# A change to a kernel

A Trainium2 kernel in raw Bass. Each change is traced through the code before it is run; then its result is given, and at the end why.

## The inputs

From the reference program:

~~~python
D_MODEL = 1024
BATCH = 1
SEQ = 256
DEPTH = 2
CHUNK = 64
EPS = 1e-6
ROPE_BASE = 10000.0
RET_HEADS = 4
RET_DIM = 128
RET_VDIM = 128
ATT_HEADS = 8
ATT_DIM = 64
ATT_LEFT_CHUNKS = 8
REL_CLIP = 128
REL_SIZE = CHUNK - 1 + REL_CLIP + 1
SB_HEADS = 16
SB_DIM = 64
SB_BLOCK = 128
N_EXPERTS = 16
N_GROUPS = 4
TOP_K = 2
D_EXPERT = 512
N_EVEN = (DEPTH + 1) // 2
N_ODD = DEPTH // 2
RET_W = RET_HEADS * RET_DIM
RET_VW = RET_HEADS * RET_VDIM
ATT_W = ATT_HEADS * ATT_DIM
EVEN_IN = 2 * RET_W + 2 * RET_VW + 3 * ATT_W
EVEN_MIX = RET_VW + ATT_W
EVEN_SPLITS = (RET_W, 2 * RET_W, 2 * RET_W + RET_VW, 2 * RET_W + 2 * RET_VW,
               2 * RET_W + 2 * RET_VW + ATT_W, 2 * RET_W + 2 * RET_VW + 2 * ATT_W)
SB_W = SB_HEADS * SB_DIM
ODD_IN = 3 * SB_W
HEAD_DIM = 64
N_A_LAYERS = DEPTH // 2
N_B_LAYERS = DEPTH - N_A_LAYERS
MEM_LEN = 256
MEM_HEADS = 4
MEM_W = MEM_HEADS * HEAD_DIM
RWKV_HEADS = (D_MODEL - MEM_W) // HEAD_DIM
RWKV_W = RWKV_HEADS * HEAD_DIM
BLOCK = 128
def setup_inputs(seed=0):
    out = dict(first_inputs(seed))
    for name, value in second_inputs(seed + 1).items():
        if name != "x":
            out[name + "_2"] = value
    return out
def setup_inputs(seed=0):
    import zlib
    import numpy as np
    out = dict(_drawn_inputs(seed))
    spreads = {}
    factors = {'att_q_norm_g': 8.0,
     'att_k_norm_g': 3.64,
     'ffn_pre_norm_2': 4.765,
     'mix_norm_2': 3.517,
     'ffn_post_norm_2': 5.769,
     'mem_norm_2': 8.0,
     'mem_q_norm_2': 8.0,
     'mem_k_norm_2': 8.0,
     'a_w_up_2': 5.368,
     'a_a0_2': 3.176,
     'a_kk_scale_2': 64.0,
     'a_k_a_2': 6.016,
     'a_lnx_g_2': 52.633,
     'a_lnx_b_2': 64.0,
     'b_q_norm_2': 8.0,
     'kv_norm_2': 22.355,
     'kv_k_norm_2': 21.697,
     'rel_bias_2': 17.36}
    for name, (base, spread) in spreads.items():
        noise = np.random.default_rng([zlib.crc32(name.encode()), seed]).standard_normal(out[name].shape)
        drawn = base * np.exp(spread * noise) if base else spread * noise
        out[name] = __import__('jax').numpy.asarray(drawn.astype(out[name].dtype))
    for name, factor in factors.items():
        out[name] = (out[name] * factor).astype(out[name].dtype)
    return out
~~~

## The kernel

This version passes the check below. Parts that the changes do not touch are left out, as marked.

~~~python
from contextlib import ExitStack
import math
import numpy as np
import concourse.bass as bass
from concourse import mybir
F32 = mybir.dt.float32
F32R = mybir.dt.float32r
BF16 = mybir.dt.bfloat16
U32 = mybir.dt.uint32
I32 = mybir.dt.int32
ALU = mybir.AluOpType
ACT = mybir.ActivationFunctionType
AX = mybir.AxisListType
P = 128
T = 256
NT = T // P
D = 1024
KD = D // P
# ... lines 19 to 21 left out
RAW, EXTRA = 3, 3
PIECE = 2048
# ... lines 24 to 30 left out
NE = 16
# ... lines 32 to 41 stand in the diff
    + [("down", FFN_CHUNKS - 1)]
# ... lines 43 to 47 left out
ADA_ROWS = [(0, 1), (2,), (3, 4), (5,)]
ADA_ORDER = [(s, i, t, j) for s, js in enumerate(ADA_ROWS) for t in range(KD) for i, j in enumerate(js)]
ADA_ENDS = [sum(KD * len(js) for js in ADA_ROWS[:s + 1]) for s in range(len(ADA_ROWS))]
# ... lines 51 to 55 left out
def constants():
# ... lines 57 to 63 stand in the diff
    keep = np.concatenate([
# ... lines 65 to 104 left out
class Plan:
    def __init__(self):
        self.pieces = []
        self.held = [None] * (RAW + EXTRA)
        self.loads = [0] * (RAW + EXTRA)
        self.slot = 0
        self.ada_order = []
        self.gemms = {}
# ... lines 113 to 122 stand in the diff
            self.slot = (s + 1) % RAW
    def rwkv(self):
        self.pieces.append(dict(kind="rwkv", what=0, slot=0, after=[self.held[0], self.held[1]], landed=0))
        self.held[0] = self.held[1] = ("rwkv_over", 1)
        self.slot = 2
# ... lines 128 to 130 left out
    def gemm(self, name, width, deep=KD, feat=(), between=()):
        g = dict(base=self.gemm_chunks, n=-(-width // 512), width=width, pieces=[], parts=[], split=self.split, deep=deep)
        between = list(between)
        for c in range(g["n"]):
# ... lines 135 to 137 left out
            parts = [(lo, cols, k0, ks) for lo in range(0, w, cols) for k0 in range(0, deep, ks)]
# ... lines 139 to 152 left out
    def swiglu(self, name, n):
        first = len(self.pieces)
        self.swi[name] = dict(base=self.swi_chunks, n=n, first=first, no=len(self.ffn), split=self.split,
                              pieces=list(range(first, first + 3 * n)))
        for kind, c in FFN_ORDER:
            self.split += 1
# ... lines 159 to 186 stand in the diff
    p = Plan()
    for row in range(KD):
# ... lines 189 to 198 stand in the diff
    p.gemm("a_out", D)
# ... lines 200 to 206 left out
PL = plan()
STAGES = {**PL.gemms, **PL.swi}
NORMS = ["n_mem", "n_even", "n_moe0", "n_odd", "n_moe1", "n_pre0", "n_mix0", "n_post0", "n_kv", "n_mix1", "n_post1"]
SHIFTED = ["n_even", "n_moe0", "n_odd", "n_moe1"]
# ... lines 211 to 216 left out
HT, XN, PROJ, ROWS, WORK = 0, 2048, 4096, 11264, 15360
POOL = 24576
X_STEPS = {"even_out": "resid", "moe0": "halves", "odd_out": "resid", "moe1": "halves", "pre0": "tokens",
           "a_out": "resid", "post0": "tokens", "pre1": "tokens", "b_out": "resid", "post1": "tokens"}
X_PIECES = {"resid": 2, "halves": 3, "tokens": 3}
X_BASE = {nm: sum(X_PIECES[k] for k in list(X_STEPS.values())[:i]) for i, nm in enumerate(X_STEPS)}
X_NEW = {nm: i + 1 for i, nm in enumerate(X_STEPS)}
NORM_OF = {"n_moe0": "even_out", "n_odd": "moe0", "n_moe1": "odd_out", "n_pre0": "moe1", "n_mix0": "pre0",
# ... lines 225 to 229 left out
    src = NORM_OF[nm]
    kind, at, new = X_STEPS[src], X_BASE[src], ("x_new", X_NEW[src])
# ... lines 232 to 245 left out
JOB_BASE = {"att": 0, "mem0": 8, "mem1": 12, "dil": 16}
def build(nc, a, out):
    ctx = ExitStack()
    with ctx:
# ... lines 250 to 252 left out
        def sem(name):
            if name not in sems:
                sems[name] = ctx.enter_context(nc.semaphore(name))
            return sems[name]
        scratch_bias = nc.dram_tensor("bias_rows", [20, 512], F32, kind="Internal").ap()
# ... lines 258 to 260 left out
        w_lo = sb("w_lo", [P, RAW, PIECE], F32R)
        h_both = sb("h_both", [P, 2, KD, T], F32R)
        h_hi, h_lo = h_both[:, 0], h_both[:, 1]
# ... lines 264 to 279 left out
        psum = ctx.enter_context(nc.psum_tensor("psum", [P, 8, 512], F32))
        def bank(b, n=1):
            return psum[:, b, :] if n == 1 else psum[:, b:b + n, :].rearrange("p b n -> p (b n)")
        def view(off, *dims):
            n = int(np.prod(dims))
            v = pool[:, off:off + n]
            if len(dims) == 2:
                return v.rearrange("p (a b) -> p a b", a=dims[0])
            if len(dims) == 3:
                return v.rearrange("p (a b c) -> p a b c", a=dims[0], b=dims[1])
            return v
# ... lines 291 to 295 left out
        ident = K["ident"]
# ... lines 297 to 300 left out
        grow = [[view(ROWS + 2048 * l + 1024 * j, D) for j in range(2)] for l in range(2)]
        def piece(n):
            s = PL.pieces[n]["slot"]
            return ring[:, s * PIECE:(s + 1) * PIECE] if s < RAW else view(PROJ + PIECE * (s - RAW), PIECE)
# ... lines 305 to 345 left out
        for nm, first, last in (("n_pre0", 4, 3), ("n_post0", 4, None), ("n_post1", 4, None), ("n_odd", None, 3), ("n_mix0", None, 3),
                                ("n_mix1", None, 3)):
# ... lines 348 to 388 left out
        comb_b = view(WORK, 4, T)
# ... lines 390 to 397 stand in the diff
        hid = [view(WORK + 4096, 2, HC), view(WORK + 4608, 2, HC)]
        comb_t = view(WORK + 5120, T)[0:NE, :]
# ... lines 400 to 427 left out
        gate = view(HT, NT, 768)
# ... lines 429 to 433 left out
        turn = pool[:, ROWS + 1536:ROWS + 3840].rearrange("p (w c n) -> p w c n", w=2, c=3)
# ... lines 435 to 541 left out
        def _(sp):
# ... lines 543 to 555 left out
            def static_piece(n):
# ... lines 557 to 570 left out
                elif kind == "rwkv":
                    for m, (o, src) in enumerate((
# ... lines 573 to 575 left out
                        rows = rwkv_par[64:P] if m == 1 else rwkv_par[0:src.shape[0]]
# ... lines 577 to 580 left out
            def moe(name):
                m, layer = PL.swi[name], int(name[-1])
                sp.wait_ge(sem("order"), layer + 1)
                group = [sp.value_load(order_i[0:1, 0:1], min_val=0, max_val=3)]
                for n in range(m["first"], m["first"] + 6 * NE):
                    if n == m["first"] + 3:
                        group += [sp.value_load(order_i[0:1, r:r + 1], min_val=0, max_val=3) for r in range(1, 4)]
                    pc = PL.pieces[n]
                    kind, (_, c, half) = pc["kind"], pc["what"]
# ... lines 590 to 596 stand in the diff
                    else:
                        w = a[{"egate": "exp_w_gate", "eup": "exp_w_up"}[kind]][layer, 4 * group[1 + c // 4] + c % 4]
                        load(n, w.rearrange("(k p) n -> p k n", p=P)[:, 4 * half:4 * half + 4, :], 4)
            n = 0
            while n < len(PL.pieces):
                kind, what = PL.pieces[n]["kind"], PL.pieces[n]["what"]
# ... lines 603 to 716 left out
            pl.wait_ge(sem("w_used"), PL.done_at[PL.gemms["b_q"]["base"]])
# ... lines 718 to 724 left out
        def flat(v):
            return v if len(v.shape) == 2 else v.rearrange("p a b -> p (a b)")
# ... lines 727 to 761 left out
        def _(pe):
# ... lines 763 to 835 left out
                        pe.wait_ge(sem("w_lo"), g["split"] + n + 1)
# ... lines 837 to 860 left out
                        m.then_inc(sem("w_used"), 1)
# ... lines 862 to 869 left out
                    pe.wait_ge(sem("w_lo"), U0 + n + 1)
# ... lines 871 to 886 left out
                    m.then_inc(sem("w_used"), 1)
                def down(c):
                    n, end = FFN_AT["down", c], c == FFN_CHUNKS - 1
                    pe.wait_ge(sem("w_lo"), U0 + n + 1)
# ... lines 891 to 903 left out
                    m.then_inc(sem("w_used"), 1)
# ... lines 905 to 945 left out
                            pe.wait_ge(sem("mod_rows_in"), 1)
# ... lines 947 to 990 left out
            def gate_row_1(s, b):
                pe.wait_ge(sem("ada1_used"), ADA_ENDS[s])
                pe.wait_ge(sem("ada_b_in"), 64 if s == 1 else 96)
                for h in range(2):
                    m = pe.matmul(bank(b + h), K["ones"], ada_sums[s][:, 512 * h:512 * h + 512], start=True, stop=True)
                m.then_inc(sem("mod_rows"), 1)
# ... lines 997 to 1118 left out
            def moe(nm):
# ... lines 1120 to 1128 left out
                        pe.wait_ge(sem("w_lo"), U0 + n + 1)
# ... lines 1130 to 1137 left out
                        pe.wait_ge(sem("w_lo"), U0 + 1)
# ... lines 1139 to 1142 left out
                        m.then_inc(sem("w_used"), 1)
# ... lines 1144 to 1150 left out
                    m.then_inc(sem("w_used"), 1)
                def wide_down(c):
                    n = at["down", c, 0]
                    pe.wait_ge(sem("w_lo"), U0 + n + 1)
                    pe.wait_ge(sem("hid_ready"), G0 + c + 2)
                    if layer == 0 and c == 0:
                        pe.wait_ge(sem("mod_rows_in"), 2)
                    wh, wl = halves(n, D)
                    hh, hl = hid_hi[:, c % 2], hid_lo[:, c % 2]
                    for f in range(2):
                        for t in range(NT):
                            ts = slice(P * t, P * t + P)
                            for h in range(2):
                                o, hs = bank(2 * t + h), slice(512 * h, 512 * h + 512)
                                last = c == WIDE - 1 and f == 1
                                pe.matmul(o, hh[:, f, ts], wh[:, f, hs], start=c == 0 and f == 0, stop=False)
# ... lines 1167 to 1177 stand in the diff
                    m.then_inc(sem("gathered"), 1)
                pe.wait_ge(sem("h_split_lo"), SPLIT_BASE["n_" + nm] + 4)
# ... lines 1180 to 1191 stand in the diff
                    for t in range(NT):
                        m = pe.matmul(bank(7)[:, T + 4 * r:T + 4 * r + 4], sel[:, t, P * r:P * r + P],
                                      comb_tok[:, NE * t + 4 * r + 4:NE * t + 4 * r + 8], start=t == 0, stop=t == NT - 1)
# ... lines 1195 to 1219 stand in the diff
                        pe.wait_ge(sem("hid_ready"), G0 + i + 1)
                    for half in range(2):
                        n = at[kind, e, half]
                        pe.wait_ge(sem("w_lo"), U0 + n + 1)
# ... lines 1224 to 1230 left out
                        m.then_inc(sem("w_used"), 1)
                def turn(e):
                    pe.wait_ge(sem("weighted"), SPARSE * layer + e + 1)
                    if e == 0:
                        pe.wait_ge(sem("wide_in"), layer + 1)
                    else:
                        pe.wait_ge(sem("hid_ready"), G0 + WIDE + e + 1)
                    for f in range(4):
# ... lines 1239 to 1248 stand in the diff
                        wh, wl = halves(n, D)
                        for f in range(2):
# ... lines 1251 to 1257 stand in the diff
                                m = pe.matmul(o, hl, wh[:, f, hs], start=False, stop=last)
# ... lines 1259 to 1271 stand in the diff
                        turn(e - 1)
                    expert_up("eup", e)
                    if e > 0:
                        expert_down(e - 1)
# ... lines 1276 to 1295 stand in the diff
            moe("moe0")
            norm("n_odd")
            def scores(s):
# ... lines 1299 to 1302 left out
                for j in range(NT):
                    for e in range(2):
                        rows, cols = slice(64 * e, 64 * e + 64), slice(P * j, T)
# ... lines 1306 to 1650 left out
        def _(act):
            done = [0]
            def step(ins):
                done[0] += 1
                ins.then_inc(sem("act_step"), 1)
                act.wait_ge(sem("act_step"), done[0])
# ... lines 1657 to 1748 left out
                        act.wait_ge(sem("w_used"), PL.done_at[G])
# ... lines 1750 to 1804 left out
                act.wait_ge(sem(f"landed{pc['slot']}"), pc["landed"] + 64 * turn)
                if not isinstance(n, int) or s["split"] + n > 2:
                    act.wait_ge(sem("w_used"), s["split"] + n - 2)
# ... lines 1808 to 1822 left out
                    act.wait_ge(sem("w_used"), U0 + FFN_AT[kind, c] + 1)
# ... lines 1824 to 1867 left out
            def row_moved(n, b):
                act.wait_ge(sem("mod_rows"), n)
                act.activation(grow[1][n - 3], bank(b, 2), ACT.Copy).then_inc(sem("mod_rows_in"), 1)
# ... lines 1871 to 1904 left out
                    act.activation(grow[0][0], bank(6, 2), ACT.Copy).then_inc(sem("mod_rows_in"), 1)
# ... lines 1906 to 1918 left out
            def router(layer):
                act.wait_ge(sem("router_ps"), layer + 1)
                act.activation(rt_sc, bank(4)[:, 0:2 * NE], ACT.Sigmoid).then_inc(sem("router_sig"), 1)
                if layer == 0:
# ... lines 1923 to 1934 stand in the diff
                    gain, shift = NGAIN[norm_nm][:, k:k + 1], NSHIFT[norm_nm][:, k:k + 1]
# ... lines 1936 to 1945 stand in the diff
                    if c == 0:
                        split(3)
                        act.wait_ge(sem("sel_T_ps"), 2 * layer + 1)
# ... lines 1949 to 1968 stand in the diff
                    act.activation(flat(hid_hi[:, e % 2]), bank(2), ACT.Copy).then_inc(sem("hid_round"), 1)
                slots(0)
                slots(1)
                for e in range(SPARSE):
# ... lines 1973 to 1980 stand in the diff
                    act.wait_ge(sem("hid_ready"), G0 + WIDE + min(e, 1))
# ... lines 1982 to 1988 stand in the diff
            router(0)
            moe("moe0", "n_moe0")
# ... lines 1991 to 2164 left out
        def _(dve):
            done = [0]
            def step(ins):
                done[0] += 1
                ins.then_inc(sem("dve_step"), 1)
                dve.wait_ge(sem("dve_step"), done[0])
# ... lines 2171 to 2246 left out
                        dve.wait_ge(sem("w_used"), PL.done_at[G])
# ... lines 2248 to 2282 left out
                                    dve.wait_ge(sem("w_used"), PL.done_at[G])
# ... lines 2284 to 2366 left out
                dve.tensor_tensor(w_lo[:, slot, :], piece(s["pieces"][r]), w_hi[:, slot, :].bitcast(F32),
                                  ALU.subtract).then_inc(sem("w_lo"), 1)
# ... lines 2369 to 2423 left out
                        dve.wait_ge(sem("w_used"), U0 + 3 * FFN_CHUNKS)
# ... lines 2425 to 2441 left out
                dve.wait_ge(sem(f"landed{PL.pieces[no]['slot']}"), PL.pieces[no]["landed"])
# ... lines 2443 to 2449 left out
            def ada_part(n):
                s, i, t, j = ADA_ORDER[n]
                buf = ADA_BUF[n]
                dve.wait_ge(sem(f"ada1_landed{buf}"), ADA_LANDED[n])
                part = ada_sums[s][:, D * i:D * i + D]
                if t > 0:
                    dve.wait_ge(sem("ada1_used"), n + 1 - len(ADA_ROWS[s]))
                elif len(ADA_ROWS[s]) == 1:
                    dve.wait_ge(sem("ada_b_in"), 64 if s == 1 else 96)
                if t == 0 and len(ADA_ROWS[s]) == 2:
                    dve.tensor_scalar(part, ada_in(n), csilu[:, 0:1], None, ALU.mult).then_inc(sem("ada1_used"), 1)
                else:
                    dve.scalar_tensor_tensor(out=part, in0=ada_in(n), scalar=csilu[:, t:t + 1], in1=part,
                                             op0=ALU.mult, op1=ALU.add).then_inc(sem("ada1_used"), 1)
# ... lines 2464 to 2547 left out
            dve.wait_ge(sem("mod_rows_in"), 1)
# ... lines 2549 to 2557 left out
            def router(layer):
# ... lines 2559 to 2601 left out
                dve.tensor_copy(order_i[:, :], order_f).then_inc(sem("order"), 1)
# ... lines 2603 to 2614 left out
                place, place_own, place_tok = small[:, 256:264], small[:, 264:272], small[:, 272:274]
# ... lines 2616 to 2624 left out
                dve.tensor_copy(comb_t, bank(5)[0:NE, 0:T]).then_inc(sem("comb_T"), 1)
                step(dve.tensor_tensor(place[:, 4:8], place[:, 4:8], sums[:, 0:4], ALU.add))
                step(dve.tensor_tensor(place_own, place, gpick, ALU.mult))
# ... lines 2628 to 2647 stand in the diff
                    dve.wait_ge(sem("w_used"), U0 + at["up", c, 0] + 1)
                    h = hid[c % 2]
# ... lines 2650 to 2656 stand in the diff
                    dve.tensor_copy(flat(hid_hi[:, c % 2]), flat(h)).then_inc(sem("hid_round"), 1)
# ... lines 2658 to 2660 left out
                def gathered(k):
                    dve.wait_ge(sem("gathered"), 8 * layer + k + 1)
                    gain, shift = NGAIN[norm_nm][:, k:k + 1], NSHIFT[norm_nm][:, k:k + 1]
                    dve.tensor_scalar(slots_a[:, k, :], bank(7)[:, 0:T], gain, shift, ALU.mult, ALU.add)
                    dve.tensor_scalar(slots_b[:, k, :], bank(7)[:, T:T + P], gain, shift, ALU.mult, ALU.add)\
                       .then_inc(sem("side_dve"), 1)
# ... lines 2667 to 2674 stand in the diff
                    split(n)
                    if n > 0:
                        ada_parts(0, n - 1)
# ... lines 2678 to 2698 stand in the diff
                        split(n + 5)
# ... lines 2700 to 2703 left out
                def turned(e):
                    i = WIDE + e
                    dve.wait_ge(sem("hid_round"), G0 + i + 1)
                    dve.tensor_tensor(flat(hid_lo[:, e % 2]), bank(2), flat(hid_hi[:, e % 2]).bitcast(F32), ALU.subtract)\
# ... lines 2708 to 2714 stand in the diff
                    dve.wait_ge(sem("scatter_ps"), 8 * layer + u + 1)
                    dve.tensor_tensor(x[:, t, cols], x[:, t, cols], bank((0, 1, 3, 0)[u]), ALU.add)\
                       .then_inc(sem("scattered"), 1)
                for e in range(SPARSE):
# ... lines 2719 to 2721 left out
                    if e == 0:
                        if layer == 1:
                            dve.wait_ge(sem("mod_rows_in"), 4)
                        dve.wait_ge(sem("w_used"), U0 + at["down", WIDE - 1, 0] + 1)
# ... lines 2726 to 2728 left out
                    if e == 3:
                        dve.wait_ge(sem("wide_in"), layer + 1)
                        for t in range(NT):
                            step(dve.tensor_tensor(x[:, t, :], x[:, t, :], y_slots[t], ALU.add))
                    if layer == 0 and e == MOD_AT + 1:
# ... lines 2734 to 2742 stand in the diff
                    split(n + 5)
                    dve.wait_ge(sem("silu_done"), G0 + WIDE + e + 2)
# ... lines 2745 to 2764 stand in the diff
                    for t in range(NT):
                        dve.wait_ge(sem("scatter_ps"), 8 * layer + 2 * h + t + 5)
# ... lines 2767 to 2812 left out
            dve.wait_ge(sem("mod_rows_in"), 3)
# ... lines 2814 to 3023 left out
~~~

## The check

Each version is built for the chip and then run in the instruction-level simulator with its race detector on. The run must end, and the outputs must be finite and agree with the reference within bounds. A version can fail by a data race, a semaphore race, a deadlock, NaN or inf, wrong values, a read of memory that it has not written, or a refusal by the build. The simulator fills memory that was never written with NaN and refuses most reads of bytes that still belong to an earlier tile.

## Change 1, to the kernel above

~~~diff
--- before.py
+++ after.py
@@ -32,10 +32,16 @@
 DFF = 2816
 HC = 256
 WIDE = 2 * 512 // HC * 2
-SPARSE = 12
+SPARSE = 8
 MOE_STEPS = WIDE + SPARSE
+MOE_SPLIT = 3 * WIDE + 6 * SPARSE
+PAIR_FROM = 3
+PAIR_ORDER = [(kind, q, j) for kind, q in (("pgate", 0), ("pup", 0), ("pgate", 1), ("pup", 1), ("pdown", 0), ("pdown", 1))
+              for j in range(4)]
+PAIR_AFTER = {("up", 3): 3, ("down", 2): 2, ("gate", 4): 2, ("up", 4): 1, ("gate", 5): 2, ("up", 5): 2, ("down", 4): 2,
+              ("gate", 6): 2, ("down", 5): 3, ("gate", 7): 3, ("up", 7): 2}
 MOD_AT = 1
-ROW_AT = 6
+ROW_AT = 3
 FFN_CHUNKS = DFF // HC
 BESIDE = 3
 FFN_ORDER = [("gate", 0), ("up", 0)] + [p for c in range(1, FFN_CHUNKS) for p in (("gate", c), ("up", c), ("down", c - 1))]\
@@ -57,7 +63,7 @@
     f = np.float32
     i = np.arange(P)
     rank, member = np.repeat(np.arange(4), 4), np.tile(np.arange(4), 4)
-    route = np.repeat(np.concatenate([np.arange(P), rank, member]).reshape(1, -1), P, 0).astype(f)
+    route = np.repeat(np.concatenate([np.arange(P), rank, member, np.arange(P) % 64]).reshape(1, -1), P, 0).astype(f)
     jj, tt = i[:, None], i[None, :]
     lower = np.array([[float(j < e) for j in range(4)] for e in range(4)]).reshape(1, 16)
     centred = np.eye(P) - ((i[:, None] // 64) == (i[None, :] // 64)) / 64.0
@@ -113,10 +119,10 @@
         self.done_at = []
         self.swi = {}
         self.ffn = []
-        self.gemm_chunks = self.swi_chunks = self.split = 0
-    def add(self, kind, what, free, slot=None):
+        self.gemm_chunks = self.swi_chunks = self.split = self.paired = 0
+    def add(self, kind, what, free, slot=None, parts=1):
         s = self.slot if slot is None else slot
-        self.loads[s] += 1
+        self.loads[s] += parts
         self.pieces.append(dict(kind=kind, what=what, slot=s, after=[self.held[s]], landed=16 * self.loads[s]))
         self.held[s] = free
         if s < RAW:
@@ -159,28 +165,35 @@
             self.add(kind, (name, c), ("w_lo", self.split))
         self.ffn.append(name)
         self.swi_chunks += n
-    def moe(self, name, wide_from):
+    def moe(self, name):
         start = len(self.pieces)
-        m = dict(base=self.swi_chunks, first=start, split=self.split, at={},
-                 pieces=list(range(start, start + 6 * NE)))
-        order = [("gate", 0, 0), ("up", 0, 0)]
+        m = dict(base=self.swi_chunks, first=start, split=self.split, at={}, pieces=[], pairs={})
+        dense = [("gate", 0, 0), ("up", 0, 0)]
         for c in range(1, WIDE):
-            order += [("gate", c, 0), ("up", c, 0), ("down", c - 1, 0)]
-        order.append(("down", WIDE - 1, 0))
+            dense += [("gate", c, 0), ("up", c, 0), ("down", c - 1, 0)]
+        dense.append(("down", WIDE - 1, 0))
+        order, paired = [], 0
+        for kind, c, half in dense:
+            n = PAIR_AFTER.get((kind, c), 0)
+            order += [(kind, c, half)] + PAIR_ORDER[paired:paired + n]
+            paired += n
         for e in range(SPARSE + 1):
             if e < SPARSE:
                 order += [("egate", e, 0), ("egate", e, 1), ("eup", e, 0), ("eup", e, 1)]
             if e > 0:
                 order += [("edown", e - 1, 0), ("edown", e - 1, 1)]
-        wide = order.index(wide_from)
         for n, (kind, c, half) in enumerate(order):
-            m["at"][kind, c, half] = n
-            self.split += 1
-            turn = (n - wide) % (RAW + EXTRA)
-            if n >= wide and turn < EXTRA:
-                self.add(kind, (name, c, half), ("w_lo", self.split), RAW + turn)
+            turn = n % (RAW + EXTRA)
+            slot = RAW + turn if turn < EXTRA else None
+            if kind in ("pgate", "pup", "pdown"):
+                m["pairs"][kind, c, half] = start + n
+                self.paired += 1
+                self.add(kind, (name, c, half), ("pair_used", self.paired), slot, 2)
             else:
-                self.add(kind, (name, c, half), ("w_lo", self.split))
+                m["at"][kind, c, half] = len(m["pieces"])
+                m["pieces"].append(start + n)
+                self.split += 1
+                self.add(kind, (name, c, half), ("w_lo", self.split), slot)
         self.swi[name] = m
         self.swi_chunks += MOE_STEPS
 def plan():
@@ -189,10 +202,10 @@
         p.ada(row, 0)
     p.gemm("even_in", EVEN_W, between=EVEN_ADA)
     p.gemm("even_out", D)
-    p.moe("moe0", ("gate", 0, 0))
+    p.moe("moe0")
     p.gemm("odd_in", ODD_W, feat=range(4))
     p.gemm("odd_out", D)
-    p.moe("moe1", ("gate", 0, 0))
+    p.moe("moe1")
     p.swiglu("pre0", FFN_CHUNKS)
     p.gemm("a_in", A_W, feat=range(5))
     p.rwkv()
@@ -390,8 +403,11 @@
         sel = view(WORK + 1024, NT, 384)
         sel_t = view(WORK + 1792, 3, T)
         small = view(WORK + 2560, 1024)
-        route = view(WORK + 3584, 160)
+        route = view(WORK + 3584, 288)
         slot_no, rank_no, member_no = route[:, 0:P], route[:, P:P + 16], route[:, P + 16:P + 32]
+        pair_no = route[:, P + 32:2 * P + 32]
+        pair_hid, pair_y = view(XN, 512), view(XN, D)
+        pair_hid_t = [view(XN + D, 512), view(XN + D + 512, 512)]
         slots_a, slots_b = view(HT, KD, T), view(PROJ + ADA_W, KD, P)
         y_slots = [view(XN, D), view(XN + D, D), view(WORK, D)]
         up_sum = [hT[:, 0:2, :], hT[:, 2:4, :]]
@@ -590,7 +606,17 @@
                     for e in pc["after"]:
                         if e is not None:
                             sp.wait_ge(sem(e[0]), e[1])
-                    if kind in ("gate", "up", "down"):
+                    if kind in ("pgate", "pup", "pdown"):
+                        w = a[{"pgate": "exp_w_gate", "pup": "exp_w_up", "pdown": "exp_w_down"}[kind]]
+                        dst = piece(n).rearrange("p (k e n) -> p k e n", k=2, e=2)
+                        for e in range(2):
+                            src = w[layer, 4 * group[3] + 2 * c + e]
+                            if kind == "pdown":
+                                src = src[P * half:P * half + P, :].rearrange("p (h n) -> p h n", h=2)
+                            else:
+                                src = src.rearrange("(k p) n -> p k n", p=P)[:, 2 * half:2 * half + 2, :]
+                            sp.dma_start(dst[:, :, e, :], src).then_inc(sem(f"landed{pc['slot']}"), 16)
+                    elif kind in ("gate", "up", "down"):
                         load(n, expert(kind, layer, 4 * group[0] + c // 2, c % 2), 2 if kind == "down" else KD)
                     elif kind == "edown":
                         load(n, expert("down", layer, 4 * group[1 + c // 4] + c % 4, half), 2)
@@ -1167,11 +1193,58 @@
                                 pe.matmul(o, hh[:, f, ts], wl[:, f, hs], start=False, stop=False)
                                 m = pe.matmul(o, hl[:, f, ts], wh[:, f, hs], start=False, stop=last)
                     m.then_inc(sem("w_used"), 1)
+                def pair_piece(kind, q, j):
+                    pc = PL.pieces[m_["pairs"][kind, q, j]]
+                    pe.wait_ge(sem(f"landed{pc['slot']}"), pc["landed"])
+                    return piece(m_["pairs"][kind, q, j]).rearrange("p (k e n) -> p k e n", k=2, e=2)
+                def pair_up(kind, q, j):
+                    if kind == "pgate" and j == 0:
+                        if q == 0:
+                            pe.wait_ge(sem("side_act"), 6 * layer + 6)
+                            pe.wait_ge(sem("side_dve"), 6 * layer + 6)
+                            if layer == 1:
+                                pe.wait_ge(sem("mod_rows_in"), 4)
+                        else:
+                            pe.wait_ge(sem("pair_hid"), 9 * layer + 4)
+                    w, b = pair_piece(kind, q, j), 6 if kind == "pgate" else 7
+                    for i in range(2):
+                        d = 2 * j + i
+                        for e in range(2):
+                            m = pe.matmul(bank(b)[64 * e:64 * e + 64, :], slots_b[:, d, 0:64], w[:, i, e, :],
+                                          start=d == 0, stop=d == KD - 1)
+                    m.then_inc(sem("pair_used"), 1)
+                def pair_turn(q):
+                    pe.wait_ge(sem("pair_hid"), 9 * layer + 4 * q + 2)
+                    for f in range(4):
+                        m = pe.transpose(bank(6)[:, P * f:P * f + P], pair_hid[:, P * f:P * f + P], ident)
+                    m.then_inc(sem("pair_hid"), 1)
+                def pair_down(q, f):
+                    if q == 0 and f == 0:
+                        pe.wait_ge(sem("pair_hid"), 9 * layer + 8)
+                    w = pair_piece("pdown", q, f)
+                    for h in range(2):
+                        for e in range(2):
+                            m = pe.matmul(bank(6 + h)[64 * e:64 * e + 64, :], pair_hid_t[q][:, P * f + 64 * e:P * f + 64 * e + 64],
+                                          w[:, h, e, :], start=q == 0 and f == 0, stop=q == 1 and f == 3)
+                    m.then_inc(sem("pair_used"), 1)
+                def pair_scatter():
+                    pe.wait_ge(sem("pair_hid"), 9 * layer + 9)
+                    for t in range(NT):
+                        for h in range(2):
+                            pe.matmul(bank(2 * t + h), sel_t[:, 2, P * t:P * t + P], pair_y[:, 512 * h:512 * h + 512],
+                                      start=False, stop=False)
+                paired = [0]
+                def pairs_after(kind, c):
+                    for kind_, q, j in PAIR_ORDER[paired[0]:paired[0] + PAIR_AFTER.get((kind, c), 0)]:
+                        if kind_ == "pdown":
+                            pair_down(q, j)
+                        else:
+                            pair_up(kind_, q, j)
+                    paired[0] += PAIR_AFTER.get((kind, c), 0)
                 def gather(k):
-                    side = 8 * layer + k
                     if k == 0:
                         pe.wait_ge(sem("routed"), 2 * layer + 2)
-                    pe.wait_ge(sem("side_act" if k % 2 == 0 else "side_dve"), side // 2 + layer + 1)
+                    pe.wait_ge(sem("side_act" if k % 2 == 0 else "side_dve"), 6 * layer + k // 2 + 2)
                     for t in range(NT):
                         m = pe.matmul(bank(6 + k % 2)[:, 0:384], xn[:, t, P * k:P * k + P], sel[:, t, :],
                                       start=t == 0, stop=t == NT - 1)
@@ -1180,12 +1253,12 @@
                 wide_up("gate", 0)
                 wide_up("up", 0)
                 pe.wait_ge(sem("routed"), 2 * layer + 1)
-                pe.wait_ge(sem("comb_act"), layer + 1)
+                pe.wait_ge(sem("side_act"), 6 * layer + 1)
                 for j in range(4):
                     r, t = j // 2, j % 2
                     m = pe.transpose(bank(6)[:, P * j:P * j + P], sel[:, t, P * r:P * r + P], ident)
                 m.then_inc(sem("sel_T_ps"), 1)
-                pe.wait_ge(sem("comb_dve"), layer + 1)
+                pe.wait_ge(sem("side_dve"), 6 * layer + 1)
                 for t in range(NT):
                     pe.transpose(bank(7)[:, P * t:P * t + P], sel[:, t, 2 * P:3 * P], ident)
                 for r in range(3):
@@ -1195,25 +1268,34 @@
                 m.then_inc(sem("sel_T_ps"), 1)
                 for c in range(1, WIDE):
                     wide_up("gate", c)
+                    if c < PAIR_FROM:
+                        gather(4 * c - 4)
+                        gather(4 * c - 3)
+                    if layer == 1 and c == ROW_AT:
+                        pe.wait_ge(sem("side_act"), 12)
+                        pe.wait_ge(sem("side_dve"), 12)
+                        gate_row_1(3, 6)
+                    pairs_after("gate", c)
                     wide_up("up", c)
+                    if c < PAIR_FROM:
+                        gather(4 * c - 2)
+                        gather(4 * c - 1)
+                    if c == 6:
+                        pair_turn(1)
+                    pairs_after("up", c)
                     wide_down(c - 1)
-                    if c < 5:
-                        gather(2 * c - 2)
-                        gather(2 * c - 1)
-                    if layer == 1 and c == ROW_AT:
-                        pe.wait_ge(sem("side_act"), 10)
-                        pe.wait_ge(sem("side_dve"), 10)
-                        gate_row_1(3, 6)
+                    if c == 4:
+                        pair_turn(0)
+                    pairs_after("down", c - 1)
+                pair_scatter()
                 wide_down(WIDE - 1)
-                def y_bank(r, h):
-                    return bank((6, 0, 6)[r] + h)
                 def expert_up(kind, e):
                     r, i = e // 4, WIDE + e
                     cols = slice(P * (r % 2), P * (r % 2) + P)
                     if kind == "egate":
                         pe.wait_ge(sem("silu_done"), G0 + i + 1)
                         if e % 4 == 0:
-                            pe.wait_ge(sem("slots_split"), 3 * layer + r + 1)
+                            pe.wait_ge(sem("slots_split"), 2 * layer + r + 1)
                     elif e > 0:
                         pe.wait_ge(sem("weighted"), SPARSE * layer + e)
                     else:
@@ -1239,10 +1321,9 @@
                         m = pe.transpose(bank(2)[:, P * f:P * f + P], flat(hid[e % 2])[:, P * f:P * f + P], ident)
                     m.then_inc(sem("hid_turned"), 1)
                 def expert_down(e):
-                    r = e // 4
                     pe.wait_ge(sem("hid_ready"), G0 + WIDE + e + 2)
-                    if e == 8:
-                        pe.wait_ge(sem("y_weighted"), 4 * layer + 1)
+                    if e == 4:
+                        pe.wait_ge(sem("y_weighted"), 3 * layer + 1)
                     for half in range(2):
                         n = at["edown", e, half]
                         pe.wait_ge(sem("w_lo"), U0 + n + 1)
@@ -1251,7 +1332,7 @@
                             hh, hl = (z[:, e % 2].rearrange("p a b -> p (a b)")[:, P * (2 * half + f):P * (2 * half + f) + P]
                                       for z in (hid_hi, hid_lo))
                             for h in range(2):
-                                o, hs = y_bank(r, h), slice(512 * h, 512 * h + 512)
+                                o, hs = bank(6 + h), slice(512 * h, 512 * h + 512)
                                 first, last = e % 4 == 0 and half == 0 and f == 0, e % 4 == 3 and half == 1 and f == 1
                                 pe.matmul(o, hh, wh[:, f, hs], start=first, stop=False)
                                 pe.matmul(o, hh, wl[:, f, hs], start=False, stop=False)
@@ -1259,13 +1340,11 @@
                         m.then_inc(sem("w_used"), 1)
                 def scatter(u):
                     t, h = u // 2, u % 2
-                    pe.wait_ge(sem("y_weighted"), 4 * layer + 2)
+                    pe.wait_ge(sem("y_weighted"), 3 * layer + 1)
                     if u == 3:
                         pe.wait_ge(sem("scattered"), 4 * layer + 1)
-                    for r in range(2):
-                        m = pe.matmul(bank((0, 1, 3, 0)[u]), sel_t[:, r, P * t:P * t + P], y_slots[r][:, 512 * h:512 * h + 512],
-                                      start=r == 0, stop=r == 1)
-                    m.then_inc(sem("scatter_ps"), 1)
+                    pe.matmul(bank((0, 1, 3, 0)[u]), sel_t[:, 0, P * t:P * t + P], y_slots[0][:, 512 * h:512 * h + 512],
+                              start=True, stop=True).then_inc(sem("scatter_ps"), 1)
                 for e in range(SPARSE):
                     expert_up("egate", e)
                     if e > 0:
@@ -1276,20 +1355,20 @@
                     if layer == 0 and e == MOD_AT:
                         pe.wait_ge(sem("wide_in"), 1)
                         modulation_1(0, lambda i: bank(3)[:, i:i + 1], range(2 * KD))
-                    if e == 10:
+                    if e == 6:
                         scatter(0)
                         scatter(1)
-                    if e == 11:
+                    if e == 7:
                         scatter(2)
                         scatter(3)
                 turn(SPARSE - 1)
                 expert_down(SPARSE - 1)
                 for h in range(2):
-                    pe.wait_ge(sem("y_weighted"), 4 * layer + h + 3)
+                    pe.wait_ge(sem("y_weighted"), 3 * layer + h + 2)
                     pe.wait_ge(sem("scattered"), 4 * layer + 4)
                     for t in range(NT):
-                        pe.matmul(bank(2 * h + t), sel_t[:, 2, P * t:P * t + P],
-                                  y_slots[2][:, 512 * h:512 * h + 512], start=True, stop=True)\
+                        pe.matmul(bank(2 * h + t), sel_t[:, 1, P * t:P * t + P],
+                                  y_slots[1][:, 512 * h:512 * h + 512], start=True, stop=True)\
                           .then_inc(sem("scatter_ps"), 1)
             norm("n_moe0")
             router(0)
@@ -1923,12 +2002,12 @@
                     act.wait_ge(sem("mod_rows"), 2)
                     act.activation(grow[0][1], bank(0, 2), ACT.Copy).then_inc(sem("mod_rows_in"), 1)
                 act.wait_ge(sem("comb_ps"), 2 * layer + 1)
-                act.activation(flat(comb_b[:, 0:2, :]), bank(6), ACT.Copy).then_inc(sem("comb_act"), 1)
+                act.activation(flat(comb_b[:, 0:2, :]), bank(6), ACT.Copy).then_inc(sem("side_act"), 1)
             def moe(nm, norm_nm):
                 m_ = PL.swi[nm]
                 G0, U0, at, layer = m_["base"], m_["split"], m_["at"], int(nm[-1])
                 def split(n):
-                    if n < 6 * NE:
+                    if n < MOE_SPLIT:
                         split_piece(nm, n, n)
                 def gathered(k):
                     act.wait_ge(sem("gathered"), 8 * layer + k + 1)
@@ -1936,10 +2015,23 @@
                     act.activation(slots_a[:, k, :], bank(6)[:, 0:T], ACT.Identity, bias=shift, scale=gain)
                     act.activation(slots_b[:, k, :], bank(6)[:, T:T + P], ACT.Identity, bias=shift, scale=gain)\
                        .then_inc(sem("side_act"), 1)
+                def pair_silu(q):
+                    act.wait_ge(sem("pair_used"), 24 * layer + 8 * q + 4)
+                    if q == 1:
+                        act.wait_ge(sem("pair_hid"), 9 * layer + 4)
+                    act.activation(pair_hid, bank(6), ACT.Silu).then_inc(sem("pair_hid"), 1)
+                def pair_turned(q):
+                    act.wait_ge(sem("pair_hid"), 9 * layer + 4 * q + 3)
+                    act.activation(pair_hid_t[q], bank(6), ACT.Copy).then_inc(sem("pair_hid"), 1)
+                def pair_out():
+                    act.wait_ge(sem("pair_used"), 24 * layer + 24)
+                    act.activation(pair_y, bank(6, 2), ACT.Copy).then_inc(sem("pair_hid"), 1)
                 for n in range(3):
                     split(n)
                 for c in range(WIDE):
                     n = at["gate", c, 0]
+                    if c == 4:
+                        pair_silu(0)
                     act.wait_ge(sem("w_used"), U0 + n + 1)
                     act.wait_ge(sem("hid_ready"), max(G0 + c, 1))
                     act.activation(flat(hid[c % 2]), bank(4), ACT.Silu).then_inc(sem("silu_done"), 1)
@@ -1949,20 +2041,29 @@
                         act.activation(flat(sel_t[:, 0:2, :]), bank(6), ACT.Copy).then_inc(sem("side_act"), 1)
                         split(4)
                     else:
+                        if c < PAIR_FROM:
+                            gathered(4 * c - 4)
                         split(n + 3)
+                        if layer == 1 and c == ROW_AT:
+                            row_moved(4, 6)
                         split(n + 4)
-                        if 1 < c < 6:
-                            gathered(2 * c - 4)
+                        if c < PAIR_FROM:
+                            gathered(4 * c - 2)
+                        if c == 5:
+                            pair_silu(1)
+                        if c == 6:
+                            pair_turned(1)
+                        if c == 7:
+                            pair_out()
                         split(n + 5)
-                        if layer == 1 and c == ROW_AT + 1:
-                            row_moved(4, 6)
+                        if c == 4:
+                            pair_turned(0)
                 def slots(r):
-                    if r != 1:
-                        act.wait_ge(sem("w_used"), U0 + at[("up", WIDE - 1, 0) if r == 0 else ("eup", 3, 1)] + 1)
-                        act.wait_ge(sem("side_act"), 5 * layer + 5)
-                        act.wait_ge(sem("side_dve"), 5 * layer + 5)
-                    src = slots_b if r == 2 else slots_a[:, :, P * r:P * r + P]
-                    act.activation(h_hi[:, :, P * (r % 2):P * (r % 2) + P], src, ACT.Copy)\
+                    if r == 0:
+                        act.wait_ge(sem("w_used"), U0 + at["up", WIDE - 1, 0] + 1)
+                        act.wait_ge(sem("side_act"), 6 * layer + 6)
+                        act.wait_ge(sem("side_dve"), 6 * layer + 6)
+                    act.activation(h_hi[:, :, P * r:P * r + P], slots_a[:, :, P * r:P * r + P], ACT.Copy)\
                        .then_inc(sem("slots_split_hi"), 1)
                 def turned(e):
                     act.wait_ge(sem("hid_turned"), SPARSE * layer + e + 1)
@@ -1973,8 +2074,6 @@
                     n = at["egate", e, 0]
                     split(n + 2)
                     split(n + 3)
-                    if e == 5:
-                        slots(2)
                     if e > 0:
                         turned(e - 1)
                     act.wait_ge(sem("w_used"), U0 + n + 2)
@@ -1982,7 +2081,7 @@
                     if e > 1:
                         act.wait_ge(sem("hid_turned"), SPARSE * layer + e - 1)
                     act.activation(flat(hid[e % 2]), bank(4), ACT.Silu).then_inc(sem("silu_done"), 1)
-                    for j in range(n + 4, at["egate", e + 1, 0] + 2 if e + 1 < SPARSE else 6 * NE):
+                    for j in range(n + 4, at["egate", e + 1, 0] + 2 if e + 1 < SPARSE else MOE_SPLIT):
                         split(j)
                 turned(SPARSE - 1)
             norm("n_moe0")
@@ -2628,20 +2727,20 @@
                 step(dve.tensor_reduce(place_tok, place_own.rearrange("p (t g) -> p t g", t=NT), AX.X, ALU.add))
                 for t in range(NT):
                     for r in range(3):
-                        m = dve.tensor_scalar(sel[:, t, P * r:P * r + P], slot_no, place_tok[:, t:t + 1],
+                        m = dve.tensor_scalar(sel[:, t, P * r:P * r + P], pair_no if r == 2 else slot_no, place_tok[:, t:t + 1],
                                               has_rank[:, 4 * t + r + 1:4 * t + r + 2], ALU.is_equal, ALU.mult)
                 m.then_inc(sem("routed"), 1)
                 for t in range(NT):
                     m = dve.tensor_scalar(xn[:, t, :], x[:, t, :], rstd[:, t:t + 1], None, ALU.mult)
                 m.then_inc(sem("routed"), 1)
                 dve.wait_ge(sem("comb_ps"), 2 * layer + 2)
-                dve.tensor_copy(flat(comb_b[:, 2:4, :]), bank(7)).then_inc(sem("comb_dve"), 1)
-            comb_slots = small[:, 288:300]
+                dve.tensor_copy(flat(comb_b[:, 2:4, :]), bank(7)).then_inc(sem("side_dve"), 1)
+            comb_slots, comb_pairs = small[:, 288:300], small[:, 300:302]
             def moe(nm, norm_nm, then):
                 m_ = PL.swi[nm]
                 G0, U0, at, layer = m_["base"], m_["split"], m_["at"], int(nm[-1])
                 def split(n):
-                    if n < 6 * NE:
+                    if n < MOE_SPLIT:
                         split_piece(nm, n, n)
                 def product(c):
                     dve.wait_ge(sem("silu_done"), G0 + c + 2)
@@ -2650,7 +2749,7 @@
                     dve.tensor_tensor(flat(h), flat(h), bank(5), ALU.mult).then_inc(sem("hid_part"), 1)
                     dve.wait_ge(sem("hid_part"), 2 * WIDE * layer + 2 * c + 1)
                     if c == 0:
-                        dve.wait_ge(sem("comb_act"), layer + 1)
+                        dve.wait_ge(sem("side_act"), 6 * layer + 1)
                     dve.tensor_tensor(h[:, :, :], h[:, :, :], bc(comb_b[:, c // 2, :].unsqueeze(1), [P, 2, T]), ALU.mult)\
                        .then_inc(sem("hid_part"), 1)
                     dve.wait_ge(sem("hid_part"), 2 * WIDE * layer + 2 * c + 2)
@@ -2667,8 +2766,8 @@
                 def ada_parts(c, i):
                     if layer == 0:
                         ada_part(3 * c + i)
-                    elif 0 < c <= KD // 2 and i < 2:
-                        ada_part(ADA_ENDS[2] + 2 * c - 2 + i)
+                    elif 0 <= 3 * c + i - 3 < KD:
+                        ada_part(ADA_ENDS[2] + 3 * c + i - 3)
                 if layer == 0:
                     dve.wait_ge(sem("mod_rows_in"), 2)
                 for n in range(4):
@@ -2678,21 +2777,35 @@
                 product(0)
                 dve.wait_ge(sem("sel_T_ps"), 2 * layer + 2)
                 dve.tensor_copy(sel_t[:, 2, :], bank(7)[:, 0:T])
-                dve.tensor_copy(comb_slots, bank(7)[:, T:T + 12]).then_inc(sem("side_dve"), 1)
+                step(dve.tensor_copy(comb_slots, bank(7)[:, T:T + 12]))
+                for e in range(2):
+                    rows = slice(64 * e, 64 * e + 64)
+                    m = dve.tensor_copy(comb_pairs[rows, :], comb_slots[rows, 8 + e:12:2])
+                m.then_inc(sem("side_dve"), 1)
                 split(4)
                 def slots(r):
-                    dve.wait_ge(sem("slots_split_hi"), 3 * layer + r + 1)
-                    cols = slice(P * (r % 2), P * (r % 2) + P)
-                    src = slots_b if r == 2 else slots_a[:, :, cols]
-                    dve.tensor_tensor(h_lo[:, :, cols], src, h_hi[:, :, cols].bitcast(F32), ALU.subtract)\
+                    dve.wait_ge(sem("slots_split_hi"), 2 * layer + r + 1)
+                    cols = slice(P * r, P * r + P)
+                    dve.tensor_tensor(h_lo[:, :, cols], slots_a[:, :, cols], h_hi[:, :, cols].bitcast(F32), ALU.subtract)\
                        .then_inc(sem("slots_split"), 1)
+                def pair_product(q):
+                    dve.wait_ge(sem("pair_used"), 24 * layer + 8 * q + 8)
+                    dve.wait_ge(sem("pair_hid"), 9 * layer + 4 * q + 1)
+                    dve.scalar_tensor_tensor(out=pair_hid, in0=pair_hid, scalar=comb_pairs[:, q:q + 1], in1=bank(7),
+                                             op0=ALU.mult, op1=ALU.mult).then_inc(sem("pair_hid"), 1)
                 for c in range(1, WIDE):
                     n = at["gate", c, 0]
+                    if c < PAIR_FROM:
+                        gathered(4 * c - 3)
                     split(n + 3)
                     ada_parts(c, 0)
+                    if c == 6:
+                        pair_product(1)
                     product(c)
-                    if 1 < c < 6:
-                        gathered(2 * c - 3)
+                    if c == 4:
+                        pair_product(0)
+                    if c < PAIR_FROM:
+                        gathered(4 * c - 1)
                     split(n + 4)
                     ada_parts(c, 1)
                     if c < WIDE - 1:
@@ -2708,7 +2821,7 @@
                        .then_inc(sem("hid_ready"), 1)
                 def group_done(r):
                     dve.wait_ge(sem("w_used"), U0 + at["edown", 4 * r + 3, 1] + 1)
-                    dve.tensor_tensor(y_slots[r], bank((6, 0)[r], 2), grow[layer][1], ALU.mult)\
+                    dve.tensor_tensor(y_slots[r], bank(6, 2), grow[layer][1], ALU.mult)\
                        .then_inc(sem("y_weighted"), 1)
                 def scattered(u):
                     t, cols = u // 2, slice(512 * (u % 2), 512 * (u % 2) + 512)
@@ -2734,9 +2847,6 @@
                         mod_cols(1, (0,), 3)
                     if e == 5:
                         group_done(0)
-                        slots(2)
-                    if e == 9:
-                        group_done(1)
                     if e > 0:
                         turned(e - 1)
                     split(n + 4)
@@ -2745,20 +2855,20 @@
                     dve.wait_ge(sem("w_used"), U0 + at["eup", e, 1] + 1)
                     dve.scalar_tensor_tensor(out=flat(hid[e % 2]), in0=flat(hid[e % 2]), scalar=comb_slots[:, e:e + 1],
                                              in1=bank(5), op0=ALU.mult, op1=ALU.mult).then_inc(sem("weighted"), 1)
-                    for j in range(n + 6, at["egate", e + 1, 0] + 2 if e + 1 < SPARSE else 6 * NE):
+                    for j in range(n + 6, at["egate", e + 1, 0] + 2 if e + 1 < SPARSE else MOE_SPLIT):
                         split(j)
-                    if e == 10:
+                    if e == 6:
                         scattered(0)
                         scattered(1)
-                    if e == 11:
+                    if e == 7:
                         scattered(2)
                         scattered(3)
                 turned(SPARSE - 1)
                 split_piece(then, 0, 0)
-                dve.wait_ge(sem("w_used"), U0 + 6 * NE)
+                dve.wait_ge(sem("w_used"), U0 + MOE_SPLIT)
                 for h in range(2):
                     cols = slice(512 * h, 512 * h + 512)
-                    dve.tensor_tensor(y_slots[2][:, cols], bank(6 + h), grow[layer][1][:, cols], ALU.mult)\
+                    dve.tensor_tensor(y_slots[1][:, cols], bank(6 + h), grow[layer][1][:, cols], ALU.mult)\
                        .then_inc(sem("y_weighted"), 1)
                 for h in range(2):
                     cols = slice(512 * h, 512 * h + 512)
~~~

### Trace

1. The diff in order.
- Constants: SPARSE 12→8, `MOE_SPLIT`, `PAIR_ORDER`, `PAIR_AFTER`, `ROW_AT` 6→3; `route` 160→288 columns.
- Plan: `parts`, `paired`; 24 pair pieces per layer held by `pair_used`; `at` now counts split pieces only.
- - Views: `pair_no` in `route`; `pair_hid`, `pair_y`, `pair_hid_t` in XN.
- SP: two DMAs per pair piece on `landed{slot}`.
- PE: `pair_up`, `pair_turn`, `pair_down`, `pair_scatter` on banks 6, 7 and 0-3; gathers moved to c=1, 2; `gate_row_1(3, 6)` moved between gate and up at c=3; `y_weighted` 4→3 per layer.
- ACT: `side_act` replaces `comb_act`; pair steps; `row_moved(4, 6)` at c=3; `slots` loses r=2.
- DVE: `side_dve` replaces `comb_dve`; `sel` uses `pair_no` for r=2; `ada_parts` rescheduled for layer 1; `comb_pairs`; `pair_product`; `group_done(1)` removed.

2. Piece counts. WIDE = 2*512//256*2 = 8, so MOE_SPLIT = 24 + 48 = 72. `PAIR_AFTER` sums to 3+2+2+1+2+2+2+2+3+3+2 = 24, and 72+24 = 96 = 6*NE, which is the extent of the SP loop. The first pair piece follows ("up", 3), past `m["first"] + 3`, so `group[3]` is loaded before use. Does PE consume in plan order? The plan takes gate c, up c, down c-1, each followed by its pairs; PE calls `pairs_after` at the same three places. The orders agree.

3. Landing counts. `self.loads[s] += parts` with 2 gives +32, and each of two `dma_start(...)` adds 16. PE waits for the cumulative `pc["landed"]`, so an intermediate count never releases it.

4. Side counts. `side_act`: comb, sel_t, gathered 0, 2, 4, 6 = 6. `side_dve`: comb, comb_pairs, gathered 1, 3, 5, 7 = 6. Gather k waits for 6L + k//2 + 2: k=0 needs 2 (both copies out of bank 6), k=2 needs 3 (gathered(0)), k=7 needs 5 (gathered(5)). The last read before each overwrite is covered, and `pgate` at 6L+6 covers gathered 6 and 7.

5. Routing in duplicate. `np.arange(P) % 64` sits at columns 160:288, and `pair_no` is `route[:, P + 32:2 * P + 32]`, the same range. It ends at WORK+3872, below `hid` at WORK+4096. The DMA that fills `route` is left out. With groups in descending order of size and one group per token, the fourth holds at most 256/4 = 64. `comb_slots[rows, 8 + e:12:2]` gives experts e and e+2, matching SP's `2 * c + e`.

6. The chain on `pair_hid`, per layer: silu 1, product 2, turn 3, turned 4, then 5, 6, 7, 8, and `pair_out` 9. Each incrementer waits for the preceding value directly, or through `pair_used`: `pair_silu(1)` waits for 9L+4, and `pair_out` waits for 24L+24, whose `pdown` pieces sit behind `9 * layer + 8`. Could pgate q=1 overwrite bank 6 early? It waits for 4, after `pair_turned(0)` has copied it. Could `pair_y` overwrite live `pair_hid`? The turn of q=1 (7) is already past.

7. PSUM bits. In `pair_up` e=0 writes partitions 0-63 and e=1 writes 64-127, which are different quadrants. The Trainium skill's PSUM page confines a `first_mm` clear to the bank and the quadrants written, so neither start destroys the other's sum. `pair_scatter` uses `start=False` into banks 0-3, which `wide_down` has opened, and precedes the closing `wide_down(WIDE - 1)`.

8. Sparse tail. `y_weighted`: `group_done(0)` plus two halves = 3 per layer, against waits 3L+1, 3L+2 and 3L+3. `expert_down(4)` waits for 3L+1, and DVE runs `group_done(0)` at e=5 on edown(3), which PE issued at e=4. Nothing is left circular there.

9. The moved row. On layer 1 at c=3 PE runs `wide_up("gate", 3)`, then `gate_row_1(3, 6)`, then `wide_up("up", 3)`. The row's first line is `pe.wait_ge(sem("ada1_used"), ADA_ENDS[s])`. The row lengths are 16, 8, 16, 8, so the ends are 16, 24, 40, 48, and PE wants 48. When is the 48th increment made?

10. Running `ada_parts` for layer 1, which calls `ada_part(40 + 3 * c + i - 3)` while that offset lies in 0..7:
- c=0: offsets -3, -2, -1, none.
- c=1: 0, 1, 2. c=2: 3, 4, 5. (The call with i=2 is in left-out lines; this does not change the last trip.)
- c=3, i=0: 6, `ada_part(46)`. c=3, i=1: 7, `ada_part(47)`.
`ada_part(n)` gives one increment, and its wait `n + 1 - len(ADA_ROWS[s])` shows the count follows n. So 48 arrives only with `ada_part(47)`, at c=3, i=1.

11. DVE order at c=3: `split(n + 3)`, `ada_parts(3, 0)`, `product(3)`, `split(n + 4)`, `ada_parts(3, 1)`. `product(3)` holds `dve.wait_ge(sem("w_used"), U0 + at["up", c, 0] + 1)`. With dense order gate0, up0, gate1, up1, down0, gate2, up2, down1, gate3, up3, `at["up", 3, 0]` = 9, so DVE needs `w_used` at U0+10. PE has reached only U0+9 after gate3; the tenth increment comes from `wide_up("up", 3)`, behind the row.

12. Could another path open it? The side waits of 12 are met: gathered(6) and gathered(7) are issued at c=2 and do not depend on the row. ACT at c=3 runs `split(n + 3)` and then `row_moved(4, 6)`, which waits for `mod_rows` from the same blocked PE matmuls; it supplies neither `ada1_used` nor `w_used`. The old schedule ended its parts at c=4, and the row stood at c=6 after the down piece, so the cycle was absent. On layer 0 the row branch is skipped, so layer 0 gets through.

13. Weighing. PE waits for `ada1_used` 48, held by DVE behind `product(3)`; DVE waits for `w_used` U0+10, held by PE behind `gate_row_1`. Both are program order on in-order queues, so the cycle does not depend on timing. No race or wrong value was found on the earlier path. The forecast is a deadlock in the second expert layer at chunk 3, before any output.

Verdict before the run: it deadlocks (chance of passing: 4 in 100).

### Result

The version deadlocked.

~~~text
DeadlockException: Deadlock detected!
simulate(): machine quiescent with 6 timeline(s) still parked — deadlock:
  Core 0: ACT waits for SP, SP waits for PE, PE waits for ACT.
  Core 0: ACT is stuck at I-15149 (EventSemaphore, just before kernel.py:1887): landed4 (Sem107) is 128 and must be >= 144. SP I-400 (DMACopy, kernel.py:571) would add 16, but comes 2 instructions after I-397, where SP is stuck; 25 more instructions would add to it.
  Core 0: SP is stuck at I-397 (DMACopy, kernel.py:618): pair_used (Sem109) is 16 and must be >= 17. PE I-3567 (Matmult, kernel.py:1227) would add 1, but comes 4 instructions after I-3563, where PE is stuck; 31 more instructions would add to it.
  Core 0: PE is stuck at I-3563 (EventSemaphore, just before kernel.py:1227): pair_hid (Sem183) is 7 and must be >= 8. ACT I-15152 (Activation, kernel.py:2025) would add 1, but comes 2 instructions after I-15149, where ACT is stuck; 10 more instructions would add to it.
  Core 0: DVE is stuck at I-17935 (TensorTensor, kernel.py:2466): w_split_hi (Sem175) is 39 and must be >= 40. ACT I-15150 (Activation, kernel.py:1887) would add 1, but comes 1 instruction after I-15149, where ACT is stuck; 297 more instructions would add to it.
  Core 0: PL is stuck at I-1566 (DMACopy, kernel.py:703): ada1_used (Sem139) is 19 and must be >= 20. DVE I-17938 (TensorScalarPtr, kernel.py:2561) would add 1, but comes 2 instructions after I-17935, where DVE is stuck; 28 more instructions would add to it.
~~~

## Trying a fix

The stall is in layer 0. ACT needs `landed4` 144, SP `pair_used` 17, PE `pair_hid` 8. Slot 4's counts put 144 at up7, place 43. SP stops at place 42, slot held by 36, the first `pdown`, which waits for `pair_turned(1)`. The change put that at c=6 behind ACT's `split(n + 4)`, up7. It must stand after `split(n + 3)`, which DVE needs before `pair_product(1)`, and before `split(n + 4)`. Layer 1 repeats the slip at c=3: gate4, place 16, reuses the slot of the first `pgate`, which needs `mod_rows_in` 4, so `row_moved` must precede `split(n + 3)`. DVE's split of gate4 also precedes `ada_part(46)` and `ada_part(47)`, which the row needs (step 11 has `product(3)`); all eight parts must precede c=3.

~~~diff
--- before.py
+++ after.py
@@ -2044,7 +2044,9 @@
                         if c < PAIR_FROM:
                             gathered(4 * c - 4)
-                        split(n + 3)
                         if layer == 1 and c == ROW_AT:
                             row_moved(4, 6)
+                        split(n + 3)
+                        if c == 6:
+                            pair_turned(1)
                         split(n + 4)
                         if c < PAIR_FROM:
@@ -2052,6 +2054,4 @@
                         if c == 5:
                             pair_silu(1)
-                        if c == 6:
-                            pair_turned(1)
                         if c == 7:
                             pair_out()
@@ -2767,6 +2767,7 @@
                     if layer == 0:
                         ada_part(3 * c + i)
-                    elif 0 <= 3 * c + i - 3 < KD:
-                        ada_part(ADA_ENDS[2] + 3 * c + i - 3)
+                    elif 0 < c < ROW_AT and i < 2:
+                        for k in range(2):
+                            ada_part(ADA_ENDS[2] + 4 * c - 4 + 2 * i + k)
                 if layer == 0:
                     dve.wait_ge(sem("mod_rows_in"), 2)
~~~

`pair_turned(1)` needs only `pair_hid` 7, which the failed run had reached, so both `pdown` and up7 can follow. In layer 1 parts 40 to 47 finish at c=2, two per call, and the row is copied before gate4 is awaited. The counts stay 9 per layer and 48. The risk is PL's left-out loads for the earlier parts, and faults in the sparse tail or the values that no run has reached yet; a pass is more likely than not. Chance of passing: 72 in 100.

The patched version passed the check.

The run confirms that both layers finish and that the bounds hold; the patched version was not run on a chip. The patch cures the fault. Its layer 1 hunks were tested only together. "all eight parts must precede c=3" is too strict: they must precede DVE's `split(n + 3)` at c=3. The patch gives up splits 11 in layer 1 and 21 in both layers running ahead of the copies. The forecast guessed at PL's left-out loads.

## Why change 1 failed

The rule comes from the code's waits and the messages: an instruction behind a wait on one queue cannot release that wait. The Trainium skill's PSUM page makes the ScalarE queue strict FIFO, so a chip would hang too. Before the change, `w_lo` freed every slot of these expert pieces, so no split waited for a `pair_used` release. The row stood at c=6, after the parts had ended at c=4.

The trace in hindsight. The trace reached deadlock by a wrong cause: its layer 1 cycle was never run. Steps 9 to 11 decided it, and they hold on the printed code.

Step 12, "layer 0 gets through", is false: layer 0 stops at chunk 6. Step 13, "a deadlock in the second expert layer at chunk 3", is false as the first fault: it is the first expert layer. Step 6 checked `pair_hid` only against its own increments and `pair_used`, and left out the splits ahead of `pair_turned(1)`.

The patched version ends the eight parts at c=2, i=1, so it does not rest on the left-out call with i=2. Step 5's route load and group order do rest on left-out lines. Step 12 also missed that `row_moved(4, 6)` stood behind a split whose piece waits, through its slot, for the row. For the same reason step 13's "DVE waits for `w_used` U0+10" is false: in layer 1 DVE would already stop at `split(n + 3)`, the split of gate4, before it reached `product(3)`. This cycle too is read from the code, since the failing run stopped in layer 0.

To carry over. When new pieces with their own release semaphore are merged into a slot rotation, check, for each engine that frees them or whose increment that release waits for, directly or through other engines, that no earlier wait on its queue needs a piece that SP loads after it has waited for that release. After finding one deadlock, run the earlier layer to its last chunk before ranking it first.
